# A change to a kernel

A Trainium2 kernel in raw Bass. Each change is traced through the code before it is run; then its result is given, and at the end why.

## The inputs

From the reference program:

~~~python
D_MODEL = 1024
BATCH = 1
SEQ = 512
DEPTH = 2
N_META = 16
MLA_HEADS = 8
Q_LORA = 384
KV_LORA = 256
QK_NOPE = 64
QK_ROPE = 32
V_HEAD = 64
ROPE_THETA = 10000.0
Q_BLOCK = 128
HG_HEADS = 4
HG_KDIM = 128
HG_VDIM = 128
HG_CHUNK = 64
D_FF = 2816
EPS = 1e-6
NEG_BIG = -1e30
F_MIN = 1e-20
MLA_WIDTH = MLA_HEADS * V_HEAD
HG_FWIDTH = HG_HEADS * HG_KDIM
HG_WIDTH = HG_HEADS * HG_VDIM
IN_SPLITS = (Q_LORA, KV_LORA, QK_ROPE, HG_FWIDTH, HG_FWIDTH, HG_WIDTH, HG_WIDTH, D_MODEL, D_MODEL)
D_IN = sum(IN_SPLITS)
DEPTH_2 = 1
SSM_WIDTH = D_MODEL // 2
SSM_GROUP = 16
SSM_GROUPS = SSM_WIDTH // SSM_GROUP
SSM_STATE = 64
N_HEADS = 8
HEAD_DIM = 64
ATTN_WIDTH = N_HEADS * HEAD_DIM
KV_DIM = HEAD_DIM
IDX_HEADS = 4
IDX_DIM = 64
INDEX_TOPK = 256
N_BRANCH = 2
D_FF_2 = -(-8 * D_MODEL // (3 * 256)) * 256
RMS_EPS = 1e-6
DT_MIN = 1e-3
DT_MAX = 1e-1
IN_SIZES = (SSM_WIDTH, ATTN_WIDTH, KV_DIM, KV_DIM, IDX_HEADS * IDX_DIM, IDX_DIM, IDX_HEADS, N_BRANCH * D_MODEL)
def setup_inputs(seed=0):
    out = dict(first_inputs(seed))
    for name, value in second_inputs(seed + 1).items():
        if name != "x":
            out[name + "_2"] = value
    return out
def setup_inputs(seed=0):
    import zlib
    import numpy as np
    out = dict(_drawn_inputs(seed))
    spreads = {}
    factors = {'ffn1_norm': 3.308,
     'mix_norm': 3.058,
     'q_norm': 8.0,
     'kv_norm': 8.0,
     'hg_lb_raw': 2.827,
     'hg_norm': 4.759,
     'ffn2_norm': 3.972,
     'norm1_g_2': 4.723,
     'A_re_2': 64.0,
     'A_im_2': 36.392,
     'log_dt_2': 36.976,
     'B_re_2': 51.296,
     'B_im_2': 51.168,
     'C_re_2': 51.352,
     'C_im_2': 51.816,
     'b_glu_2': 44.317,
     'q_norm_g_2': 8.0,
     'k_norm_g_2': 8.0,
     'idx_k_norm_g_2': 7.672,
     'norm2_g_2': 3.569}
    for name, (base, spread) in spreads.items():
        noise = np.random.default_rng([zlib.crc32(name.encode()), seed]).standard_normal(out[name].shape)
        drawn = base * np.exp(spread * noise) if base else spread * noise
        out[name] = __import__('jax').numpy.asarray(drawn.astype(out[name].dtype))
    for name, factor in factors.items():
        out[name] = (out[name] * factor).astype(out[name].dtype)
    return out
~~~

## The kernel

This version passes the check below. Parts that the changes do not touch are left out, as marked.

~~~python
from contextlib import ExitStack
import itertools
import numpy as np
import concourse.bass as bass
from concourse import mybir
F32 = mybir.dt.float32
F32R = mybir.dt.float32r
I32 = mybir.dt.int32
ALU = mybir.AluOpType
ACT = mybir.ActivationFunctionType
AX = mybir.AxisListType.X
P = 128
D = 1024
KD = D // P
N_META, SEQ = 16, 512
T1 = N_META + SEQ
DEPTH = 2
# ... lines 18 to 38 left out
U_HG = U_UKV + 8
U_GATE = U_HG + 16
U_PROJ = U_GATE + 16
# ... lines 42 to 44 left out
assert LAYER % 4 == 0
# ... lines 46 to 55 left out
assert len(KT1) == LAYER
# ... lines 57 to 59 left out
TT1 = [(0, 16)] + [(16 + 128 * i, 128) for i in range(4)]
# ... lines 61 to 88 left out
def build(nc, a, out):
    with ExitStack() as ctx:
# ... lines 91 to 114 left out
        rstd = at("rstd", [P, T1])
# ... lines 116 to 156 left out
        gate_stored = [ctx.enter_context(nc.semaphore(f"gate_stored{i}")) for i in range(2)]
        S = {n: ctx.enter_context(nc.semaphore(n)) for n in ("apart warm s5v_in gate_sig gates_in split_hi split_done gemm_done evacuated norm_act x_ready ss_done rms_done rstd_ok "
                  "w_prod w_own w_p1 w_read w_free w_gate w_sum w_hi w_lo w_x w_t w_thi w_tlo silu_done a_done ahi_done a_ready sig_done m_done mhi_done m_ready consts_in params_in "
# ... lines 160 to 167 left out
        gscr = nc.dram_tensor("gate_scratch", [2 * KD, P, T1], F32, kind="Internal").ap()
# ... lines 169 to 236 left out
        gates1 = gat[:, :].rearrange("p (m t) -> p m t", t=T1)
        gates2 = gat[:, 0:2 * KD * SEQ].rearrange("p (m t) -> p m t", t=SEQ)
        hgv = [gst[:, 0, :], gst[:, 1, :], negt[:, 0:T1], negt[:, T1:2 * T1]]
        HK4 = 512
        ORDINARY = 2
# ... lines 242 to 251 left out
        class Plan:
            def __init__(self, steps, slices, units):
                self.slices, self.units = slices, units
                self.tiles = [(k, kt, kk) for k, kt in units for kk in range(kt)]
                self.parts, self.done, at = [], [], 0
                for n in range(steps):
                    self.parts.append([])
                    self.done.append([])
                    for x in slices(n):
                        self.parts[-1].append(self.tiles[at:at + x])
                        self.done[-1].append([units.index((k, kt)) for k, kt, kk in self.tiles[at:at + x] if kk == kt - 1])
                        at += x
                assert at == len(self.tiles), (at, len(self.tiles))
            def ends(self, n, slot):
                return self.done[n][slot]
        class PlanHG(Plan):
# ... lines 268 to 276 stand in the diff
        KI, VW, K2, U0, Q0 = 2, 3, 4, 5, 9
        EARLY = 2
        LATE = EARLY + 7
        MORE2 = [(U_GATE2 + g, KD) for g in range(LATE, 16)] + [(U_GLU + j, 4) for j in range(4)] + [(U_PROJ2 + m, 4) for m in range(KD - 2)]
        GELU_AT, GLU_AT, HT_AT = 9, 13, 20
        def slices2(n):
            if n == 0:
                return 8, 3
            if n < 8:
                return 2, 2
            if n < 10:
                return 2, 1
            if n == 10:
                return 6, 3
            if n == 11:
                return 2, 1
# ... lines 293 to 300 left out
        class Attn:
            def __init__(self, tt, name, sets, first=0):
                self.tt, self.first, self.groups = tt, first, len(tt) - first
                self.n = self.groups * HEADS
                self.sets = sets
# ... lines 306 to 314 left out
            def score(self, n):
                return self.sets[n % 2]
            def turned(self, n, x, rows, sz):
                return bank[2][0:rows, x * 128:x * 128 + sz] if x < 4 else self.score(n)[0:rows, 1, 384:384 + sz]
        at1 = [Attn(TT1, f"mla{l}", (aux45, pair[1]), int(l == DEPTH - 1)) for l in range(DEPTH)]
# ... lines 320 to 323 left out
        def mask1(i, c0, c1):
            st, sz = TT1[i]
# ... lines 326 to 332 left out
        def _(sp):
# ... lines 334 to 343 left out
            def ffn(l, ub, gate, up, down, up0, hold=False, fs=None):
                f0, k = 0, ub
                for nf in SEGS:
                    first = ORDINARY if f0 == 0 and fs is not None else 0
                    for j in range(2 * first):
                        load(l, k + 2 * j, cols(gate, l, 0, KD, (f0 + j) * P), KD)
# ... lines 350 to 352 left out
                    with sp.Fori(0, nf // 2 - first) as i:
                        for j in range(2):
                            f, kj = f0 + 2 * first + j, k + 4 * first + 2 * j
                            pair_ = [cols(gate, l, 0, KD, f * P + i * (2 * P)), cols(up, l, 0, KD, up0 + f * P + i * (2 * P))]
# ... lines 357 to 370 left out
            for l in range(DEPTH):
# ... lines 372 to 383 left out
                tiles(l, U_GATE, a["w_in"], 2 * KD, KD, h0 + 2048)
# ... lines 385 to 397 left out
        def _(pool):
            pool.sem_inc(S["gemm_done"], SPL)
            pool.sem_inc(S["evacuated"], PAIRS)
# ... lines 401 to 444 left out
            for l in range(DEPTH):
# ... lines 446 to 452 left out
                run(l, U_GATE, [KD] * 4, 4, 2)
# ... lines 454 to 503 left out
            assert tabs[0] == 8
# ... lines 505 to 511 left out
        def _(pe):
            def gemm(l, k, kt, xs, th, i=0, ready=None, t0=0, sums=None, part=None, alone=False):
# ... lines 514 to 521 left out
                def term(kk, n):
# ... lines 523 to 526 left out
                    if 2 * th == SEQ:
                        return nc.tensor.matmul(pp[:, 0, :], wk, x[:, kk, t0:t0 + SEQ], start=first, stop=last)
                    for h in range(2):
                        mm = nc.tensor.matmul(pp[:, h, 0:th], wk, x[:, kk, t0 + h * th:t0 + (h + 1) * th], start=first, stop=last)
# ... lines 531 to 562 left out
            def winograd(l, k, n, i, fs, th):
# ... lines 564 to 578 left out
                up, gate = (wh[:, s, :], wl[:, s, :]), (wh[:, s1, :], wl[:, s1, :])
# ... lines 580 to 582 left out
                pe.wait_ge(S["w_tlo"], 4 * fs + 4)
# ... lines 584 to 592 left out
                product(1, weights(*gate, HK4), combined(3), lo=(S["split_done"], U(l, k + 1, i) + 1)).then_inc(S["gemm_done"], 1)
# ... lines 594 to 628 left out
            def proj(l, ub, y, th, yr, t0=0):
                with pe.Fori(0, KD // 4) as i:
                    for j in range(4):
                        gemm(l, ub + j, 4, y, th, i, ready=(lambda kk: (S["yo_ready"], yr + kk + 1)) if j == 0 else None, t0=t0)
            def wo(l, ub, th, m0):
                for part in (range(KD - 1), (KD - 1,)):
                    for j in range(2):
                        for kk in part:
                            if j == 0:
                                pe.wait_ge(S["m_ready"], m0 + kk + 1)
# ... lines 639 to 641 left out
            def attention(A, lhs_q, rhs_k, v_of, mask_of, between=None, after=None, tail=None):
                tt, sm = A.tt, A.sem
                ctr = {"r": 0}
                def scores(n):
                    i, h = A.at(n)
                    st, sz = tt[i]
                    K = st + sz
# ... lines 649 to 657 left out
                    for b, c0, c1 in parts:
                        mm = nc.tensor.matmul(b[0:sz, 0:c1 - c0], lhs_q(h, st, sz), rhs_k(h, c0, c1), start=True, stop=mask_of(i, c0, c1)[2] is None)
                        m0, m1, msk = mask_of(i, c0, c1)
                        if msk is not None:
                            mm = nc.tensor.matmul(b[0:sz, m0:m1], identr[:, :] if sz == P else ident[0:sz, 0:sz], msk, start=False, stop=True)
# ... lines 663 to 718 left out
            def v_turns(src, base, tiles=range(len(TT1)), free=None):
                for i in tiles:
                    st, sz = TT1[i]
# ... lines 722 to 729 left out
            for l in range(DEPTH):
# ... lines 731 to 742 left out
                def rotate(u, pa=aux45, src=SG):
                    pe.wait_ge(S["evacuated"], U(l, u) + 1 + PAIRS)
                    for h in range(2):
                        mm = nc.tensor.matmul(pa[:, h, 0:th], rotm, tm(src)[:, h * th:(h + 1) * th], start=True, stop=True)
                    mm.then_inc(S["rot_done"], 1)
                rotate(U_C + 5)
                gemm(l, U_UQ + 4, KQ, (ah, al), th)
                gemm(l, U_UQ + 5, KQ, (ah, al), th)
                for j in range(8):
                    if j == 1:
                        rotate(U_UQ + 4, aux45, GS)
                    if j == 2:
                        rotate(U_UQ + 5, aux67, SG)
                    gemm(l, U_UKV + j, KKV, (ah[:, KQ:KQ + KKV, :], al[:, KQ:KQ + KKV, :]), th,
                         ready=(lambda kk: (S["x_ready"], xb + KD + KQ + kk + 1)) if j == 0 else None)
# ... lines 758 to 764 stand in the diff
                            if kk < 2:
                                continue
                            if kk in (4, 6):
                                v_tiles(kk // 2)
                        gemm(l, k, kt, (xh, xl), th, part=(kk,), alone=True)
                        if n == slot == 0 and kk == KD - 1:
                            v_tiles(4)
                            pe.wait_ge(S["vt_copied"], l * 10 + 4)
                t0, T = real(l)
                def first_gate(x):
                    if x == 0:
                        pe.wait_ge(S["evacuated"], U(l, U_GATE) + PAIRS)
                        gemm(l, U_GATE, KD, (xh, xl), T // 2, t0=t0)
                pe.wait_ge(S["evacuated"], U(l, U_HG) + PAIRS)
                for kk in range(2):
# ... lines 780 to 786 left out
                lv = 0
                for i, (st, sz) in enumerate(TT1):
                    nl = sz.bit_length()
                    for m in range(nl):
                        if m or i == 0:
                            pe.wait_ge(S["kd_ready"], l * LEVELS + lv + 1)
                        if lv >= 2:
                            pe.wait_ge(S["merged_lv"], l * LEVELS + lv - 1)
                        for h in range(HG):
# ... lines 796 to 799 left out
                            mm = nc.tensor.matmul(bank[lv % 2][0:sz, h * 128:h * 128 + n], lt, rt, start=True, stop=True)
                        mm.then_inc(S["lv_done"], 1)
                        if lv in GATE_AT[1:]:
                            gemm(l, U_GATE + GATE_AT.index(lv), KD, (xh, xl), T // 2, t0=t0)
                        lv += 1
                    more_tiles = i < len(TT1) - 1
# ... lines 806 to 815 left out
                    pe.wait_ge(S["merged_lv"], l * LEVELS + lv)
# ... lines 817 to 844 left out
                for x in range(KD):
                    gemm(l, U_PROJ + x, 4, (ah[:, 0:4, :], al[:, 0:4, :]), T // 2, t0=t0,
# ... lines 847 to 852 left out
                proj(l, U_PROJ + KD, (ah[:, 4:8, :], al[:, 4:8, :]), T // 2, l * 8 + 4, t0)
# ... lines 854 to 953 left out
            def more2(n, slot):
                for k, kt, kk in PLAN2.parts[n][slot]:
# ... lines 956 to 973 left out
        def _(act):
# ... lines 975 to 982 left out
            def ahead(l, k, i=0, turns=1):
                kts = KT2 if l is None else KT1 + KT1[:AHEAD]
                if k + AHEAD < len(kts):
                    first = 0 if turns > 1 else 4 * i if isinstance(i, int) else 0
                    n = {kts[k + AHEAD + first + 4 * t] for t in range(turns)}
                    assert len(n) == 1
# ... lines 989 to 992 left out
            def rms(n, T, width, dst, pa=aux45, e=0, f=1.0):
                act.wait_ge(S["ss_done"], n + 1)
                nc.scalar.activation(halves(dst[:, 0:T], T), pa[:, :, 0:T // 2], ACT.Sqrt, scale=1.0 / (width * f * f),
# ... lines 996 to 1015 left out
            def ffn(l, ub, fi, T, nrm, gain, last, hook=None, fs=None, own=None):
# ... lines 1017 to 1020 left out
                for g, nf in enumerate(SEGS):
                    def turn(i, turns, k=k, f0=f0, g=g, tile0=0, early=False):
                        if fs is not None and not early:
                            w_his(l, k + 3, wpair(fs, g, i), i)
                        for j in range(2):
                            n = fi * FT + f0 + j + i * 2
                            if j == 1 and fs is not None and not early:
                                act.wait_ge(S["w_gate"], wpair(fs, g, i) + 1)
                            else:
                                act.wait_ge(S["evacuated"], U(l, k + 2 * j, i) + 1 + PAIRS)
                            nc.scalar.activation(tm(SG, T), tm(GS, T), ACT.Silu).then_inc(S["silu_done"], 1)
                            if j == 0 and fs is not None and not early:
                                act.wait_ge(S["w_prod"], wpair(fs, g, i) * 5 + 6)
                                nc.scalar.activation(tm(SQA)[:, 0:T // 2], wbank[0][:, 0:T // 2], ACT.Copy).then_inc(S["w_p1"], 1)
                            else:
                                ahead(l, k + 2 * j, i, turns)
                            act.wait_ge(S["a_done"], n + 1)
# ... lines 1038 to 1044 stand in the diff
                    peel = nf != KD
                    early = ORDINARY if g == 0 and fs is not None else 0
                    if early:
                        for i in range(early):
                            turn(i, 1, early=True)
                        with act.Fori(0, nf // 2 - early) as i:
                            turn(i, nf // 2 - early, k + 4 * early, f0 + 2 * early, tile0=2 * early)
                    else:
                        with act.Fori(0, nf // 2 - peel) as i:
                            turn(i, nf // 2 - peel)
                    if peel:
                        turn(nf // 2 - 1, 1)
                    k += 2 * nf
                    if g == len(SEGS) - 1:
                        last(l, k, nrm, gain, T)
                    elif hook is not None:
# ... lines 1061 to 1067 left out
            def residual(l, ub, nrm, gain, T):
# ... lines 1069 to 1072 left out
                rms(nrm, T, D, rstd)
            def residual_twice(l, ub, nrm, gain, T):
# ... lines 1075 to 1082 left out
                    ahead(l, ub + m)
                act.wait_ge(S["ss_done"], nrm + 1)
                nc.scalar.activation(halves(rstd2[:, :], T), aux45[:, :, 0:T // 2], ACT.Copy, scale=EPS).then_inc(S["f_var"], 1)
                rms(nrm, T, D, rstd)
            def store(l, ub, nrm, gain, T):
                for m in range(KD):
                    ahead(l, ub + m)
                    act.wait_ge(S["evacuated"], U(l, ub + m) + 1 + PAIRS)
                    act.dma_start(out[m * P:(m + 1) * P, :], hT[:, m, N_META:T1]).then_inc(S["stored"], 16)
            def gate(l, ub, g, T, sets):
                act.wait_ge(S["evacuated"], U(l, ub + g) + 1 + PAIRS)
                if l is None:
                    ins = nc.scalar.activation(gst[:, g % 2, 0:T], gst[:, g % 2, 0:T], ACT.Tanh, scale=0.5)
                else:
                    ins = nc.scalar.activation(gst[:, g % 2, 0:T], gst[:, g % 2, 0:T], ACT.Sigmoid)
                ins.then_inc(S["gate_sig"], 1)
# ... lines 1099 to 1109 stand in the diff
                    nc.scalar.activation(mh[:, m, 0:T], tm(MB[m % 2], T), ACT.Copy).then_inc(S["mhi_done"], 1)
                    ahead(l, ub + m)
            def attention(A, between=None, scale=None):
                tt, sm = A.tt, A.sem
                for n in range(A.n):
                    i, h = A.at(n)
                    st, sz = tt[i]
                    K = st + sz
                    act.wait_ge(sm["max_done"], n + 1)
                    if n >= 2:
                        act.wait_ge(sm["pt_done"], rounds_until(A, n - 2))
                    if K > 512:
                        src, dst = A.score(n)[0:sz, :, 0:K // 2], pbuf[n % 2][0:sz, 0:K].rearrange("p (a t) -> p a t", a=2)
                    else:
                        src, dst = A.score(n)[0:sz, 0, 0:K], pbuf[n % 2][0:sz, 0:K]
                    nc.scalar.activation(dst, src, ACT.Exp, bias=nmx[0:sz, n:n + 1], scale=1.0 if scale is None else scale[0:sz, n:n + 1],
# ... lines 1126 to 1143 left out
            rms(0, T1, D, rstd)
            for l in range(DEPTH):
# ... lines 1146 to 1166 left out
                def hg_inputs(n):
                    for slot in range(2):
                        for q in PLANS[l].ends(n, slot):
                            ahead(l, U_HG + q)
                    if n == PLANS[l].silu:
                        act.wait_ge(S["evacuated"], U(l, U_HG + 8) + PAIRS)
                        for x in (HQ, HGT):
                            for j in range(4):
                                nc.scalar.activation(x[:, j, :], x[:, j, :], ACT.Silu).then_inc(S["hg_act"], 1)
                    if n == PLANS[l].sig:
                        act.wait_ge(S["evacuated"], U(l, U_HG + 12) + PAIRS)
                        for j in range(4):
                            nc.scalar.activation(HK[:, j, :], HF[:, j, :], ACT.Sigmoid, scale=-1.0)
                            nc.scalar.activation(HF[:, j, :], HF[:, j, :], ACT.Sigmoid).then_inc(S["hg_act"], 1)
                attention(at1[l], hg_inputs)
                for i, (st, sz) in enumerate(TT1):
                    act.wait_ge(S["vt_done"], l * 10 + 5 + i + 1)
                    nc.scalar.activation(vtok2[0:sz, i, :], bank[3 - i % 2][0:sz, :], ACT.Copy).then_inc(S["vt_copied"], 1)
                t0, T = real(l)
# ... lines 1186 to 1194 stand in the diff
                                             ACT.Copy).then_inc(S["kht_copied"], 1)
                    else:
# ... lines 1197 to 1205 stand in the diff
                act.wait_ge(S["o_evac"], l * 5 + 5)
                for h in range(HG):
                    nc.scalar.activation(tm(HSQ[h]), HQ[:, h, :], ACT.Square).then_inc(S["hgsq"], 1)
                act.wait_ge(S["hgss"], l + 1)
                nc.scalar.activation(halves(tm(HRMS), T1), aux45[:, :, 0:T1 // 2], ACT.Sqrt,
                                     scale=1.0 / 128, bias=eps[:, 0:1]).then_inc(S["hgrms"], 1)
                ahead(l, U_PROJ)
                ahead(l, U_PROJ + 1)
                for h in range(HG):
                    act.wait_ge(S["yb_in"], l * HG + h + 1)
                    nc.scalar.activation(ah[:, 4 + h, :], tm((A32, SQ)[h % 2]), ACT.Copy).then_inc(S["ybhi"], 1)
                    for x in range(2 if h < HG - 1 else 0):
                        ahead(l, U_PROJ + 2 + 2 * h + x)
                merged(l, U_PROJ + KD, T, l * KD)
                residual(l, U_WO, nb + 3, lambda m: gcur[:, 2 * KD + m:2 * KD + m + 1], T)
                if l < DEPTH - 1:
                    ffn(l, U_F2, l * 2 + 1, T, nb + 4, lambda m: gcur[:, 3 * KD + m:3 * KD + m + 1], residual, None, 1,
                        lambda m: gcur[:, 2 * KD + m:2 * KD + m + 1])
            def s5_tables(g, m):
                if (g, m) == (0, 0):
                    for dst, name in ((Br, "B_re"), (Bi, "B_im"), (Cr, "C_re"), (Ci, "C_im")):
                        act.dma_start(dst.rearrange("p g c -> p (g c)"), a[name]).then_inc(S["s5_par"], 16)
# ... lines 1228 to 1243 left out
            def gates(g0, g1):
                for g in range(g0, g1):
                    gate(None, U_GATE2, g, SEQ, DEPTH)
# ... lines 1247 to 1263 left out
            def relu(n):
                K = 128 * (n // 4 + 2)
# ... lines 1266 to 1321 left out
            gates(0, EARLY)
# ... lines 1323 to 1326 left out
            for b in range(4):
                if b < 3:
                    rows_of_chunk(b + 1)
                gates(EARLY + 2 * b, EARLY + 2 * b + 1)
# ... lines 1331 to 1339 left out
                if b < 3:
                    gates(EARLY + 2 * b + 1, EARLY + 2 * b + 2)
            def s5_out(n):
# ... lines 1343 to 1349 left out
                for slot in range(2 if n else 0):
                    for q in PLAN2.ends(n - 1, slot):
                        if LATE + q < 16:
                            gates(LATE + q, LATE + q + 1)
                    for q in PLAN2.ends(n - 2, slot) if n >= 2 else ():
# ... lines 1355 to 1362 left out
                if n == GLU_AT:
                    for x in range(2):
                        act.wait_ge(gate_stored[x], (DEPTH * KD + KD) * 16)
                    act.wait_ge(S["gemm_done"], U(None, U_GLU) + SPL)
                    act.dma_start(gates2, gscr[:, :, 0:SEQ].rearrange("m p t -> p m t")).then_inc(S["gates_in"], 16)
# ... lines 1368 to 1378 left out
            assert [MORE2[q][0] - U_PROJ2 for n in range(30) for x in range(2) for q in PLAN2.ends(n, x)][-1] == 4
# ... lines 1380 to 1389 left out
        def _(dve):
            step = Seq(dve, S["dve_step"])
            v = nc.vector
            def evac(l, k, dst, scale, th, i=0, alone=False):
                dve.wait_ge(S["gemm_done"], U(l, k, i) + 1 + SPL)
                v.tensor_tensor(halves(dst, th), psum_pair(0 if alone else k, th), halves(scale, th), ALU.mult).then_inc(S["evacuated"], 1)
            def evac_tanh(k, dst, gate):
                dve.wait_ge(S["gemm_done"], U(None, k) + 1 + SPL)
                v.scalar_tensor_tensor(dst, gate, 1.0, psum_pair(k, SEQ // 2).rearrange("p a t -> p (a t)"), ALU.add, ALU.mult).then_inc(S["evacuated"], 1)
# ... lines 1399 to 1405 left out
            def inv_rms(n, T, dst, count=None):
                dve.wait_ge(S["rms_done"], n + 1)
                v.reciprocal(dst[:, 0:T], dst[:, 0:T]).then_inc(S["rstd_ok"], 1)
# ... lines 1409 to 1414 left out
            def residual(l, ub, factor, t0, nrm, gain, T):
                for m in range(KD):
                    add_residual(l, ub + m, m, factor, T)
                    prep(t0 + m, hT[:, m, T1 - T:T1], gain(m), xh[:, m, 0:T], xl[:, m, 0:T], T, m == 0)
                inv_rms(nrm, T, rstd)
            def residual_twice(l, ub, factor, t0, gain, T):
                def tile(m):
                    dve.wait_ge(S["norm_act"], t0 + m + 1)
# ... lines 1423 to 1428 left out
                    for dst, sq in ((SQA, SQ2[m % 2]), (A32, (SG, US)[m % 2])):
                        if m == 0:
                            ins = v.tensor_copy(tm(dst, T), tm(sq, T))
                        else:
                            ins = v.tensor_tensor(tm(dst, T), tm(dst, T), tm(sq, T), ALU.add)
# ... lines 1434 to 1462 left out
            def w_tlo(fs, kk, th):
                dve.wait_ge(S["w_thi"], 4 * fs + kk + 1)
                v.tensor_tensor(wtl(th)[:, :, kk, :], wt32(th)[:, :, kk, :], wth(th)[:, :, kk, :].bitcast(F32), ALU.subtract).then_inc(S["w_tlo"], 1)
            def winograd(l, k, n, i, T):
# ... lines 1467 to 1484 left out
                v.tensor_tensor(tm(GS, T), tm(GS, T), rstd[:, 0:T], ALU.mult).then_inc(S["w_gate"], 1)
                dve.wait_ge(S["w_prod"], n * 5 + 10)
                dve.wait_ge(S["w_read"], n * 3 + 3)
                v.tensor_tensor(tm(US)[:, th:T], d, u4, ALU.add).then_inc(S["w_free"], 1)
                dve.wait_ge(S["w_free"], n + 2)
                v.tensor_tensor(tm(US, T), tm(US, T), rstd[:, 0:T], ALU.mult).then_inc(S["w_own"], 1)
                dve.wait_ge(S["w_own"], n * 3 + 3)
            def ffn(l, ub, fi, T, factor, last, hook=None, fs=None, own=None):
                k, f0, th = ub, 0, T // 2
                apart(dve)
                def activated(n, tile):
                    dve.wait_ge(S["silu_done"], n + 1)
                    v.tensor_tensor(tm(A32, T), tm(SG, T), tm(US, T), ALU.mult).then_inc(S["a_done"], 1)
                    dve.wait_ge(S["ahi_done"], n + 1)
                    fsl = bass.ds(tile, 1)
                    v.tensor_tensor(al[:, fsl, 0:T].rearrange("p o t -> p (o t)"), tm(A32, T),
                                    ah[:, fsl, 0:T].rearrange("p o t -> p (o t)").bitcast(F32), ALU.subtract).then_inc(S["a_ready"], 1)
                for g, nf in enumerate(SEGS):
                    early = ORDINARY if g == 0 and fs is not None else 0
# ... lines 1504 to 1519 stand in the diff
                            if j == 1 and fs is not None:
                                winograd(l, kj, wpair(fs, g, i), i, T)
                            else:
                                if fs is not None:
                                    w_sums(l, kj + 2, wpair(fs, g, i), i)
                                evac(l, kj, tm(GS, T), rstd[:, 0:T], th, i)
                                dve.wait_ge(S["gemm_done"], U(l, kj + 1, i) + 1 + SPL)
                                v.tensor_tensor(halves(tm(US, T), th), psum_pair(kj + 1, th), halves(rstd[:, 0:T], th),
                                                ALU.mult).then_inc(S["evacuated"], 1 if fs is None else 3)
                                dve.wait_ge(S["evacuated"], U(l, kj + 1, i) + 1 + PAIRS)
                            activated(fi * FT + f0 + tile, tile)
                    k += 2 * nf
                    if g < len(SEGS) - 1 and hook is not None:
                        for m in range(KD):
                            add_residual(l, k + m, m, factor, T)
# ... lines 1535 to 1543 left out
            def gate(l, ub, g, T, sets, scale):
                if g >= 2:
                    dve.wait_ge(gate_stored[g % 2], sets * (KD * 16) + g // 2 * 16)
                evac(l, ub + g, gst[:, g % 2, 0:T], scale, T // 2)
            def gated(l, k, m, gates, T):
                if l is None:
                    return evac_tanh(k, gates[:, m, :], gates[:, m, :])
                evac(l, k, gates[:, m, :], gates[:, m, :], T // 2)
            def merged(l, ub, gates, T, m0):
                def lo(m):
                    dve.wait_ge(S["mhi_done"], m0 + m + 1)
                    v.tensor_tensor(ml[:, m, 0:T], tm(MB[m % 2], T), mh[:, m, 0:T].bitcast(F32), ALU.subtract).then_inc(S["m_ready"], 1)
                for m in range(KD):
                    if m >= 2:
                        dve.wait_ge(S["m_ready"], m0 + m - 1)
                    buf = tm(MB[m % 2], T)
                    if l is None:
                        evac_tanh(ub + m, buf, gates[:, KD + m, :])
                    else:
                        evac(l, ub + m, buf, gates[:, KD + m, :], T // 2)
                    dve.wait_ge(S["evacuated"], U(l, ub + m) + 1 + PAIRS)
                    v.tensor_tensor(buf, buf, gates[:, m, :], ALU.add).then_inc(S["m_done"], 1)
# ... lines 1566 to 1568 left out
            def attention(A, out_to, between=None, before=None, scale=None, tail=None):
                tt, sm = A.tt, A.sem
                ctr = {"r": 0}
                def row_max(n):
                    i, h = A.at(n)
                    st, sz = tt[i]
                    K = st + sz
# ... lines 1576 to 1655 left out
            inv_rms(0, T1, rstd)
            for l in range(DEPTH):
# ... lines 1658 to 1665 left out
                for j in range(KQ + KKV):
                    evac(l, U_C + j, ckr[:, j, :], rstd[:, :], th)
# ... lines 1668 to 1681 left out
                evac(l, U_C + 5, tm(SG), rstd[:, :], th)
# ... lines 1683 to 1708 left out
                def v_copies(*tiles):
                    for i in tiles:
                        st, sz = TT1[i]
                        dve.wait_ge(S["vt_done"], l * 10 + i + 1)
                        v.tensor_copy(vtok[0:sz, i, :], bank[3 - i % 2][0:sz, :]).then_inc(S["vt_copied"], 1)
                v_copies(0, 1)
                hg_dst = [x[:, j, :] for x in (HQ, HGT, HF) for j in range(4)] + hgv
                def hg_evac(n, slot):
                    if n == slot == 0:
                        v_copies(2, 3, 4)
                    for q in PLANS[l].ends(n, slot):
                        evac(l, U_HG + q, hg_dst[q], rstd[:, :], th, alone=True)
                def hg_inputs(n):
                    hg_evac(n, 1)
                    if PLANS[l].f <= n < PLANS[l].f + 4:
                        j = n - PLANS[l].f
                        dve.wait_ge(S["hg_act"], l * 12 + 8 + j + 1)
                        step(v.tensor_scalar(HF[:, j, :], HF[:, j, :], pcur[:, 9 + j:10 + j], pcur[:, 5 + j:6 + j], ALU.mult, ALU.add))
                        v.tensor_scalar(HF[:, j, :], HF[:, j, :], 1e-20, None, ALU.max)
                        step(v.tensor_scalar(HK[:, j, :], HK[:, j, :], pcur[:, 9 + j:10 + j], None, ALU.mult))
                attention(at1[l], oT, hg_inputs, lambda n: hg_evac(n, 0))
# ... lines 1730 to 1737 stand in the diff
                    def blk(x, m, st=st, sz=sz):
                        return x[:, :, st:st + sz].rearrange("p h (b m) -> p h b m", m=m)
                    def merge(m, n, sz=sz):
                        dve.wait_ge(S["lv_done"], l * LEVELS + n + 1)
                        if n >= 1:
                            dve.wait_ge(S["merged_lv"], l * LEVELS + n)
                        apart(dve)
                        dst = attnT[0:sz, :, 0:sz]
                        msk = mask_i[0:sz, m:m + 1, 0:sz]
                        src = bank[n % 2][0:sz, :].rearrange("p (h t) -> p h t", h=HG)
                        if m == 0:
                            v.copy_predicated(dst, msk.broadcast_to([sz, HG, sz]), src[:, :, 0:sz]).then_inc(S["merged_lv"], 1)
                        else:
                            hm = 1 << (m - 1)
                            nb_ = sz // (2 * hm)
                            v.copy_predicated(dst.rearrange("p h (b m) -> p h b m", m=2 * hm)[:, :, :, hm:],
# ... lines 1754 to 1758 left out
                    dve.wait_ge(S["kd_ready"], l * LEVELS + lv + 1)
# ... lines 1760 to 1762 left out
                    due(lv)
                    lv += 1
                    for m in range(1, nl):
# ... lines 1766 to 1768 left out
                        if m >= 3:
                            dve.wait_ge(S["lv_done"], l * LEVELS + lv - 1)
                        v.tensor_tensor(qd[m % 2][:, :, 0:sz // 2].rearrange("p h (b m) -> p h b m", m=hm), blk(HQ, 2 * hm)[:, :, :, hm:], fb[:, :, :, hm:], ALU.mult)
                        v.tensor_tensor(blk(kd[m % 2], 2 * hm, 0)[:, :, :, 0:hm], blk(HK, 2 * hm)[:, :, :, 0:hm], sb[:, :, :, 0:hm],
                                        ALU.mult).then_inc(S["kd_ready"], 1)
                        dve.wait_ge(S["kd_ready"], l * LEVELS + lv + 1)
                        due(lv)
                        nb_ = sz // (2 * hm)
                        step(v.tensor_tensor(sb[:, :, :, 0:hm], sb[:, :, :, 0:hm],
                                             fb[:, :, :, 2 * hm - 1:2 * hm].broadcast_to([P, HG, nb_, hm]), ALU.mult))
                        step(v.tensor_tensor(fb[:, :, :, hm:], fb[:, :, :, hm:],
                                             fb[:, :, :, hm - 1:hm].broadcast_to([P, HG, nb_, hm]), ALU.mult))
                        merge(m - 1, lv - 1)
                        lv += 1
                    if i < len(TT1) - 1:
                        v.tensor_tensor(kh[:, :, 0:sz], HK[:, :, st:st + sz], suf[:, :, 0:sz], ALU.mult)
# ... lines 1785 to 1791 stand in the diff
                    if i == 0:
                        v.tensor_copy(Sst[:, :, :], ds).then_inc(S["s_ready"], 1)
                    else:
                        for h in range(HG):
                            ins = v.scalar_tensor_tensor(Sst[:, h, :], Sst[:, h, :], HF[:, h, st + sz - 1:st + sz], ds[:, h, :], ALU.mult, ALU.add)
                        ins.then_inc(S["s_ready"], 1)
                    dve.wait_ge(S["s_ready"], l * 4 + i + 1)
                for j in range(4):
                    dve.wait_ge(S["oth"], l * 4 + j + 1)
                    v.tensor_tensor(al[:, j, t0:T1], oT[:, j, t0:T1], ah[:, j, t0:T1].bitcast(F32), ALU.subtract).then_inc(S["yo_ready"], 1)
                def hg_out(h):
                    dve.wait_ge(S["hgb"], l * HG + h + 1)
                    step(v.tensor_tensor(halves(tm(US), th), (aux67, aux45)[h % 2][:, :, 0:th], halves(HQ[:, h, :], th), ALU.mult))
                    v.scalar_tensor_tensor(tm((A32, SQ)[h % 2]), tm(US), pcur[:, 13:14], HGT[:, h, :], ALU.mult, ALU.mult).then_inc(S["yb_in"], 1)
# ... lines 1806 to 1812 stand in the diff
                        dve.wait_ge(S["hgrms"], l + 1)
                        v.reciprocal(tm(HRMS), tm(HRMS)).then_inc(S["hginv"], 1)
                    if 3 <= x < 7:
# ... lines 1816 to 1821 stand in the diff
                    ffn(l, U_F2, l * 2 + 1, T, 0.5,
                        lambda k: residual(l, k, 0.5, xb + 2 * KD + KQ + KKV, nb + 4, lambda m: gcur[:, 3 * KD + m:3 * KD + m + 1], T),
                        None, 1, lambda m: gcur[:, 2 * KD + m:2 * KD + m + 1])
            n2 = 1 + DEPTH * NORMS
            X2 = KD + DEPTH * TILES
            th = SEQ // 2
            def reduce_angle(x, t):
                step(v.tensor_scalar(t, x, 1.0 / (2 * np.pi), MAGIC, ALU.mult, ALU.add))
                step(v.tensor_scalar(t, t, MAGIC, None, ALU.subtract))
                for part in (TWO_PI_HI, TWO_PI_MID, TWO_PI_LO):
                    step(v.scalar_tensor_tensor(x, t, -part, x, ALU.mult, ALU.add))
                return v.tensor_scalar(x, x, PI_IN, -PI_IN, ALU.min, ALU.max)
            def turns(y, t):
                step(v.tensor_scalar(t, y, MAGIC, MAGIC, ALU.add, ALU.subtract))
                return v.tensor_tensor(y, y, t, ALU.subtract)
            ar, ai = s5v[:, 0:GRP], s5v[:, GRP:2 * GRP]
# ... lines 1838 to 1841 left out
            def discretise():
# ... lines 1843 to 1877 left out
                for dst, (x1, y1), (x2, y2), op in ((cr, (nr, ar), (abi, ai), ALU.add), (ci, (abi, ar), (nr, ai), ALU.subtract)):
# ... lines 1879 to 1881 left out
                    step(v.tensor_tensor(dst, c0_, den, ALU.mult))
# ... lines 1883 to 1885 left out
                for n, (dst, x1, x2, op) in enumerate(((Dr, Br, Bi, ALU.subtract), (Di, Bi, Br, ALU.add))):
                    step(v.tensor_tensor(b_t, x2, cib, ALU.mult))
                    step(v.tensor_tensor(dst, x1, crb, ALU.mult))
                    ins = v.tensor_tensor(dst, dst, b_t, op)
# ... lines 1890 to 1902 left out
            assert next(pieces, None) is None
            dve.wait_ge(S["coef_ok"], 1)
            rstd1 = rstd[:, 0:SEQ]
# ... lines 1906 to 1920 left out
            def gates(g0, g1):
                for g in range(g0, g1):
                    gate(None, U_GATE2, g, SEQ, DEPTH, rstd2[:, :])
            def index_score(n):
                i, h = n // 4 + 1, n % 4
                K = 128 * (i + 1)
# ... lines 1927 to 1961 left out
            for j in range(13):
                evac(None, U_IN2 + j, dsts[j], rstd2[:, :], th)
                if j == 0:
                    inv_rms(n2 - 1, SEQ, rstd, n2 + 1)
# ... lines 1966 to 1982 left out
            gates(0, 1)
# ... lines 1984 to 1987 left out
            gates(1, EARLY)
            for b in range(4):
# ... lines 1990 to 2002 left out
                                ALU.subtract).then_inc(S["st_ok"], 1)
                dve.wait_ge(S["st_ok"], b + 1)
                gates(EARLY + 2 * b, EARLY + 2 * b + 1)
                if b < 3:
                    angles(b + 1)
                    pick(4)
                    gates(EARLY + 2 * b + 1, EARLY + 2 * b + 2)
                else:
                    pick(2)
            def more2(n, slot):
                for q in PLAN2.ends(n, slot):
                    k = MORE2[q][0]
                    if k < U_GLU:
                        gates(k - U_GATE2, k - U_GATE2 + 1)
                    elif k < U_PROJ2:
                        dve.wait_ge(S["gemm_done"], U(None, k) + 1 + SPL)
# ... lines 2019 to 2025 stand in the diff
                pick(1)
                if n == 28:
                    dve.wait_ge(S["oth"], DEPTH * 4 + 2)
                    v.tensor_tensor(al[:, 0:4, 0:384], oT[:, :, 0:384], ah[:, 0:4, 0:384].bitcast(F32), ALU.subtract)
                j = n - GELU_AT + 4
                if 0 <= j < 4:
                    dve.wait_ge(S["y_in"], 64)
                    uv = uT[:, j, :].rearrange("p (c j) -> p j c", j=CH)
                    v.scalar_tensor_tensor(uv, uv, vec[:, V_D + j:V_D + j + 1], yT[:, j, :].rearrange("p (j c) -> p j c", j=CH),
                                               ALU.mult, ALU.add).then_inc(S["gl_in"], 1)
                if GELU_AT + 1 <= n < GELU_AT + 3:
                    for j in range(2 * (n - GELU_AT - 1), 2 * (n - GELU_AT - 1) + 2):
                        dve.wait_ge(S["gl_act"], 2 * j + 2)
                        v.tensor_tensor(al[:, j, 0:SEQ], uT[:, j, :], ah[:, j, 0:SEQ].bitcast(F32), ALU.subtract).then_inc(S["gl_ready"], 1)
                j = n - GLU_AT - 1
# ... lines 2041 to 2051 left out
            def proj_evac(x):
                k = U_PROJ2 + KD - 2 + x
                evac_tanh(k, gates2[:, KD - 2 + x, :], gates2[:, KD - 2 + x, :])
# ... lines 2055 to 2058 left out
            merged(None, U_PROJ2 + KD, gates2, SEQ, DEPTH * KD)
# ... lines 2060 to 2065 left out
def shape_constants():
# ... lines 2067 to 2079 left out
    for lv in range(8):
        half = 1 << lv >> 1
        same = s == t if lv == 0 else (s >> lv == t >> lv) & (s & half == 0) & (t & half != 0)
        c[:, C_MASK + lv * P:C_MASK + (lv + 1) * P] = same
# ... lines 2084 to 2094 left out
def layouts(x):
# ... lines 2096 to 2109 left out
    u, q2, k2, v2, qi, ki, wi, gates = np.split(w, np.cumsum([512, 512, 64, 64, 256, 64, 4]), axis=1)
    f["w_in_2"] = np.concatenate([u, q2, k2, k2, v2, wi, np.zeros((D, 60), w.dtype), qi, ki, ki, gates], axis=1)
# ... lines 2112 to 2137 left out
~~~

## The check

Each version is built for the chip and then run in the instruction-level simulator with its race detector on. The run must end, and the outputs must be finite and agree with the reference within bounds. A version can fail by a data race, a semaphore race, a deadlock, NaN or inf, wrong values, a read of memory that it has not written, or a refusal by the build. The simulator fills memory that was never written with NaN and refuses most reads of bytes that still belong to an earlier tile. The race detector takes semaphore waits and drains, with what follows from them, as order. Queue order serves between TensorE's matmuls and transposes, except in the row-tile case below; on another engine it does not order a compute instruction's write after an earlier compute instruction's read, whatever the distance. It also counts as data races, when nothing orders them, two engines on one PSUM bank and 32-partition quadrant, reads included; two matmuls from different row tiles of one tiling mode into one bank and quadrant; and two Pool instructions in which different Q7 cores both read or both write the same 16 partitions, the cores being counted from each operand's start partition. A wait on an engine's compute instruction covers its earlier compute instructions. Most reads of SBUF or PSUM bytes last written under another tensor's name are refused, padding included.

## Change 1, to the kernel above

~~~diff
--- before.py
+++ after.py
@@ -268,9 +268,10 @@
             def __init__(self, steps, pattern, whole, silu, sig, f):
                 self.silu, self.sig, self.f = silu, sig, f
                 super().__init__(steps, lambda n: (KD, sum(pattern(n))) if n in whole else pattern(n), [(U_HG + q, KD) for q in range(16)])
-        PLANS = (PlanHG(40, lambda n: ((1, 2), (1, 2), (1, 1))[n % 3] if n < 39 else (0, 0), (0, 24, 33), 23, 32, 34),
-                 PlanHG(32, lambda n: (2, 2) if n < 26 else (0, 0), (0, 16, 24), 15, 23, 25))
-        GATE_AT = (0, 3, 5, 7, 9, 11, 14, 16, 18, 20, 23, 25, 27, 30, 32, 35)
+        PLANS = (PlanHG(40, lambda n: ((0, 3), (0, 3), (0, 2))[n % 3] if n < 39 else (0, 0), (0, 24, 33), 23, 32, 34),
+                 PlanHG(32, lambda n: (0, 4) if n < 26 else (0, 0), (0, 16, 24), 15, 23, 25))
+        GATE_AT = (0, 1, 5, 7, 9, 11, 13, 15, 17, 19, 21, 23, 25, 29, 31, 33)
+        OUT_AT = (3,) + GATE_AT[2:] + (35,)
         def real(l):
             return (N_META, SEQ) if l == DEPTH - 1 else (0, T1)
         IN2 = (10, 11, 12, 9, 8, 0, 1, 2, 3, 4, 5, 6, 7)
@@ -758,7 +759,7 @@
                 def v_tiles(*tiles):
                     v_turns(lambda j, st, sz: vT[j][:, st:st + sz], l * 10, tiles)
                 def hg_slice(n, slot):
-                    if n == 1 and slot == 0:
+                    if n == slot == 1:
                         pe.wait_ge(S["vt_copied"], l * 10 + 5)
                     for k, kt, kk in PLANS[l].parts[n][slot]:
                         if n == slot == 0:
@@ -1038,7 +1039,7 @@
                             nc.scalar.activation(ah[:, bass.ds(tile0 + j + i * 2, 1), 0:T].rearrange("p o t -> p (o t)"), tm(A32, T),
                                                  ACT.Copy).then_inc(S["ahi_done"], 1)
                             ahead(l, k + 2 * j + 1, i, turns)
-                            for kk in ((0,), (1, 2), (3,), ())[2 * i + j] if early else ():
+                            for kk in (2 * i + j,) if early else ():
                                 w_thi(fs, kk, T // 2)
                                 if kk < 2:
                                     w_tile(fs, kk + 2, T, own)
@@ -1099,11 +1100,11 @@
                 act.wait_ge(S["gate_sig"], sets * (2 * KD) + g + 1)
                 act.dma_start(gscr[g, :, 0:T], gst[:, g % 2, 0:T]).then_inc(gate_stored[g % 2], 16)
                 ahead(l, ub + g)
-            def gates_back(l, ub, T, dst, sets):
+            def gates_back(l, ub, T, dst, sets, m0):
                 for x in range(2):
-                    act.wait_ge(gate_stored[x], sets * (KD * 16) + KD * 16)
+                    act.wait_ge(gate_stored[x], sets * (KD * 16) + (m0 + KD) // 2 * 16)
                 act.wait_ge(S["gemm_done"], U(l, ub + 2 * KD) + SPL)
-                act.dma_start(dst, gscr[:, :, 0:T].rearrange("m p t -> p m t")).then_inc(S["gates_in"], 16)
+                act.dma_start(dst[:, m0:m0 + KD, :], gscr[m0:m0 + KD, :, 0:T].rearrange("m p t -> p m t")).then_inc(S["gates_in"], 16)
             def merged(l, ub, T, m0):
                 for m in range(KD):
                     act.wait_ge(S["m_done"], m0 + m + 1)
@@ -1186,9 +1187,15 @@
                 lv = g = 0
                 for i, (st, sz) in enumerate(TT1):
                     lv += sz.bit_length()
-                    while g < 2 * KD - 1 and GATE_AT[g + 1] < lv:
+                    while g < 2 * KD - 1 and OUT_AT[g] < lv:
                         gate(l, U_GATE, g, T, l)
                         g += 1
+                    if i == len(TT1) - 1:
+                        assert g == 2 * KD - 1
+                        gates = gates2 if T == SEQ else gates1
+                        gates_back(l, U_GATE, T, gates, l, 0)
+                        gate(l, U_GATE, g, T, l)
+                        gates_back(l, U_GATE, T, gates, l, KD)
                     if i < len(TT1) - 1:
                         act.wait_ge(S["kht_done"], l * 4 + i + 1)
                         nc.scalar.activation(khT[0:sz, :, :], bank[3][0:sz, :].rearrange("p (h k) -> p h k", h=HG),
@@ -1197,9 +1204,6 @@
                         act.wait_ge(S["kq_ready"], l * 5 + i + 1)
                         for j in range(4):
                             nc.scalar.activation(ah[:, j, t0:T1], oT[:, j, t0:T1], ACT.Copy).then_inc(S["oth"], 1)
-                        assert g == 2 * KD - 1
-                        gate(l, U_GATE, g, T, l)
-                        gates_back(l, U_GATE, T, gates2 if T == SEQ else gates1, l)
                     act.wait_ge(S["o_done"], l * 5 + i + 1)
                     nc.scalar.activation(HQ[:, :, st:st + sz], bank[2].rearrange("p (h t) -> p h t", h=HG)[:, :, 0:sz],
                                          ACT.Copy, scale=128 ** -0.5).then_inc(S["o_evac"], 1)
@@ -1504,16 +1508,16 @@
                     for j in range(2 * early):
                         evac(l, k + 2 * j, tm(GS, T), rstd[:, 0:T], th)
                         if j >= 1:
-                            w_tlo(fs, (0, 2, 3)[j - 1], th)
+                            w_tlo(fs, j - 1, th)
                         if j == 1:
                             w_tokens(fs, 1, T, own)
                         evac(l, k + 2 * j + 1, tm(US, T), rstd[:, 0:T], th)
                         dve.wait_ge(S["evacuated"], U(l, k + 2 * j + 1) + 1 + PAIRS)
                         activated(fi * FT + j, j)
-                        if j == 1:
-                            w_tlo(fs, 1, th)
                         if j < 3:
                             w_tokens(fs, (0, 2, 3)[j], T, own)
+                    if early:
+                        w_tlo(fs, 3, th)
                     with dve.Fori(0, nf // 2 - early) as i:
                         for j in range(2):
                             kj, tile = k + 4 * early + 2 * j, 2 * early + j + i * 2
@@ -1730,8 +1734,8 @@
                 t0, T = real(l)
                 gates = gates2 if T == SEQ else gates1
                 def due(lv):
-                    if lv in GATE_AT[1:]:
-                        gate(l, U_GATE, GATE_AT.index(lv) - 1, T, l, rstd[:, t0:T1])
+                    if lv in OUT_AT:
+                        gate(l, U_GATE, OUT_AT.index(lv), T, l, rstd[:, t0:T1])
                 lv = 0
                 for i, (st, sz) in enumerate(TT1):
                     nl = sz.bit_length()
@@ -1785,7 +1789,6 @@
                     v.tensor_tensor(qt[:, :, 0:sz], HQ[:, :, st:st + sz], HF[:, :, st:st + sz], ALU.mult).then_inc(S["kq_ready"], 1)
                     merge(nl - 1, lv - 1)
                     if i == len(TT1) - 1:
-                        gate(l, U_GATE, 2 * KD - 1, T, l, rstd[:, t0:T1])
                         continue
                     dve.wait_ge(S["ds_done"], l * 4 + i + 1)
                     ds = bank[3].rearrange("p (h v) -> p h v", h=HG)
@@ -1806,7 +1809,7 @@
                 def hg_lo(h):
                     dve.wait_ge(S["ybhi"], l * HG + h + 1)
                     v.tensor_tensor(al[:, 4 + h, :], tm((A32, SQ)[h % 2]), ah[:, 4 + h, :].bitcast(F32), ALU.subtract).then_inc(S["yo_ready"], 1)
-                dve.wait_ge(S["gates_in"], l * 16 + 16)
+                dve.wait_ge(S["gates_in"], l * 32 + 16)
                 for x in range(KD):
                     gated(l, U_PROJ + x, x, gates, T)
                     if x == 0:
@@ -1816,6 +1819,7 @@
                         hg_lo(x - 3)
                     if 2 <= x < 6:
                         hg_out(x - 2)
+                dve.wait_ge(S["gates_in"], l * 32 + 32)
                 merged(l, U_PROJ + KD, gates, T, l * KD)
                 residual(l, U_WO, 1.0, xb + KD + KQ + KKV, nb + 3, lambda m: gcur[:, 2 * KD + m:2 * KD + m + 1], T)
                 if l < DEPTH - 1:
@@ -2019,7 +2023,7 @@
                         v.tensor_copy(halves(glu[k - U_GLU], th), psum_pair(k, th)).then_inc(S["evacuated"], 1)
                     else:
                         if k == U_PROJ2:
-                            dve.wait_ge(S["gates_in"], DEPTH * 16 + 16)
+                            dve.wait_ge(S["gates_in"], DEPTH * 32 + 16)
                         gated(None, k, k - U_PROJ2, gates2, SEQ)
             def s5_out(n):
                 more2(n, 1)
~~~

### Trace

1. Hunks in order.
- PLANS: per-step tile counts move from slot 0 to slot 1. GATE_AT is renumbered and OUT_AT is new (HG level numbers for gate gemms and evacuations).
- `hg_slice`: the `vt_copied` wait moves from n=1 slot 0 to n=1 slot 1.
- ACT `ffn`: order of `w_thi`/`w_tile` in the early turns.
- `gates_back`: takes `m0`, moves half of `gscr` into half of `gates`, and increments `gates_in` by 16 per call.
- ACT HG loop: gates follow OUT_AT. Two `gates_back` calls surround the last gate, before the `kq_ready` wait.
- DVE `ffn`: order of `w_tlo`.
- DVE `due`: uses OUT_AT, and the trailing gate 15 call is removed.
- DVE: waits on `gates_in` at l*32+16 and l*32+32; the second block waits at DEPTH*32+16.

2. PLANS totals. Layer 0: 13 groups of 3+3+2 = 104, plus 3 whole units of 8 = 128 = 16*8. Layer 1: 26*4 + 24 = 128. The builder assert holds. Ends of units: at n=0 slot 0 brings 8 and slot 1 brings 3, n=1 slot 1 reaches 14, n=2 slot 1 reaches 16. Middle: before n=24 there are 64+8 = 72 tiles, so slot 0 again completes one whole unit. In layer 1, before n=16 there are 72, and before n=24 there are 112. Every unit ends in the same (n, slot) as before, so `ends` for ACT and DVE is unchanged.

3. Does the later `vt_copied` wait expose bank[3] or `vtok`? DVE `hg_evac(0, 0)` does `v_copies(2, 3, 4)` before evacuating unit 0. PE's n=0 slot 1 starts unit 1 in the same pair, so it needs unit 0's evacuation, and a wait on that covers the earlier DVE copies. The wait line inside `gemm` is left out, but the shared pair requires it. No fault shows here.

4. GATE_AT has 16 entries. OUT_AT = 3,5,7,9,11,13,15,17,19,21,23,25,29,31,33,35, also 16. Levels per tile: 0-4, 5-12, 13-20, 21-28, 29-36. PE gate 1 runs at level 1 and gate 2 at level 5, where it reuses gate 0's pair; DVE evacuates gate 0 at `due(3)`, before `kd_ready` for level 4. Middle: gate 7 is computed at 15 and evacuated at 17; gate 9 (computed at 19) needs 7 evacuated. Last: gate 15 is computed at 33 and evacuated at 35; it needs gate 13, evacuated at 31. Each evacuation comes after its gemm in level order.

5. Can `gst` reuse lock up? DVE gate g waits for the store of g-2. ACT takes gates by tile: i=0: gate 0; i=1: 1-4; i=2: 5-8; i=3: 9-11; i=4: 12-14. DVE gate 7 (level 17) needs ACT gate 5 in i=2, gate 11 (level 25) needs gate 9 in i=3, gate 14 (level 33) needs gate 12 in i=4. Each is reachable once the previous tile's output is done. `assert g == 2 * KD - 1` holds with g=15. The value of AHEAD is left out; nothing printed shows the weights of gate 1 missing at level 1.

6. First `gates_back(…, 0)`: it waits for `gate_stored[x]` >= sets*128 + 64, that is gates 0-7. Could gate 8's store fill that count early? DVE evacuates gate 8 only after `gate_stored[0]` reaches 4*16 = 64, and ACT stores it only after that evacuation. Gate 9 does the same on `gate_stored[1]`. This count is sound. The `gemm_done` wait covers gate 15's gemm, the last gate read of xh and xl; where `gat` lies is left out. ACT holds nothing DVE or PE needs at that point, because gate 13 is already stored.

7. Now the two loads. `act.dma_start(dst[:, m0:m0 + KD, :], ...).then_inc(S["gates_in"], 16)` is issued with m0=0 and then m0=8. Between them ACT executes `gate(l, U_GATE, 15)` and waits for `evacuated`, `gate_sig`, `gate_stored[x]` and `gemm_done`. Does any of these follow the first load's completion? `evacuated` and `gate_sig` come from DVE and ACT work that never waits on `gates_in`. `gate_stored` counts the stores. `gemm_done` is PE's. None does, so both loads can be in flight together.

8. Would the common ACT queue order them? The Trainium skill's DMA page says that completion is not FIFO per issuing engine, that each load posts its increments from up to 16 independent engines, and that two DMAs in flight on one semaphore can satisfy a wait before the first has landed. DVE's first wait is `dve.wait_ge(S["gates_in"], l * 32 + 16)`. For l=0 it is 16: load 0 alone, load 1 alone, or a mixture can meet it. DVE then runs `gated(l, U_PROJ + x, x, gates, T)` on `gates[:, 0..7]`, which only load 0 writes. So different increments can meet the wait, and the read it protects is unordered too.

9. Could another wait hide this? Before that wait DVE has gone through `oth`, which ACT raises after issuing both loads, but issue is not completion. The later `l * 32 + 32` comes after the eight `gated` calls, too late for them. In the passing code one load of 16 met one wait of 16. In the second block only one load follows 64 completed counts, so DEPTH*32+16 = 80 is unambiguous.

10. The `w_tlo` order: ACT makes thi 0,1,2,3 in turns 0..3, and tiles 2 and 3 in turns 0 and 1, before their thi. DVE takes lo 0,1,2 at j=1,2,3, then 3 after ACT's turn 3, whose `a_done` is already given. Four increments still meet PE's 4*fs+4. The bodies of `w_tile` and `w_tokens` are left out; no cycle shows.

11. ACT's gate 15 now precedes the `kq_ready` wait. DVE evacuates it at level 35 without needing `oth`, so this closes.

12. Weighing: plans, levels, slots and store counts hold. The fault is the shared `gates_in`, with a threshold of 16 while two unordered increments of 16 are outstanding. It arises in layer 0 on every schedule the detector considers. The values may well be right in the simulated timing, because load 0 is issued much earlier. The semaphore finding comes at the wait, ahead of the unordered read behind it. The forecast is a semaphore race on `gates_in`.

Verdict before the run: it fails with a semaphore race (chance of passing: 8 in 100).

### Result

The version passed the check. It also gave the right result on a Trainium2 chip.

## Why change 1 passed

A near version failed with a data race:

~~~text
RaceCondition: Single-core race (core 0)
WRITE(gst_78) without proper synchronization with prior op READ(gst_78) which is PE instruction #4751, but this WRITE is only synchronized with PE instructions through #4750.
Prior Instruction I-8022 :  PE Matmult out=[dt.float32@aux67_set+512:[[1024, 16], [1, 128]]] in=[dt.float32@con_65_set:[[2931, 128], [1, 128]], dt.float32@gst_78_set:[[1056, 128], [1, 16]]] start_tensor_calc=True stop_tensor_calc=True is_transpose=True tile_size=(128, 32) tile_position=(0, 0) 
[cut]
~~~

From that version to this one:

~~~diff
--- before.py
+++ after.py
@@ -272,5 +272,5 @@
                  PlanHG(32, lambda n: (0, 4) if n < 26 else (0, 0), (0, 16, 24), 15, 23, 25))
         GATE_AT = (0, 1, 5, 7, 9, 11, 13, 15, 17, 19, 21, 23, 25, 29, 31, 33)
-        OUT_AT = GATE_AT[1:] + (35,)
+        OUT_AT = (3,) + GATE_AT[2:] + (35,)
         def real(l):
             return (N_META, SEQ) if l == DEPTH - 1 else (0, T1)
~~~

The place where the near version broke is the first gate written into `gst`. `hgv` keeps HG value rows in `gst[:, 0, :]` and `gst[:, 1, :]`, and PE transposes them before the levels. Gate 0 is evacuated into `gst[:, 0, 0:T]`.

In the near version `OUT_AT = GATE_AT[1:] + (35,)` starts at 1. `due(1)` comes before `merge(m - 1, lv - 1)`, so DVE had not yet waited for any of this layer's `lv_done`. The message names the transposing read of `gst_78`, PE #4751, 16 columns wide, with the write ordered only through #4750. Likely DVE's wait for the attention's last transposes gave that cover; the lines that place them are left out.

`OUT_AT = (3,) + GATE_AT[2:] + (35,)` moves the write past `merge(0, 0)`, whose `lv_done` wait covers PE's earlier transposes. The rule that a wait on an engine's compute instruction covers its earlier compute instructions comes from the check.

`gates_in` also holds. Gate 15's store follows the first load on ACT, and the second load waits for `gate_stored[1]` at full count. By the Trainium skill's DMA page, each engine's increment lands after all its earlier writes. Both transfers have 128 partitions outermost, so all 16 engines serve each. The first load has therefore landed before the second is issued. Whether the detector reasons this way is not shown.

The trace in hindsight. Step 7 went wrong. It says "`gate_stored` counts the stores" and then "None does, so both loads can be in flight together". It did not ask which store the second call waits for. With m0=8 the threshold is `(m0 + KD) // 2 * 16` = 128 above the layer's base, which needs gate 15's store, issued after load 0 on the same queue. The DMA page's strongly ordered increment then puts load 0's writes and increments first on every engine.

Step 8 took the page's "not FIFO" and shared-semaphore warnings, which concern DMAs in flight together, and skipped this wait between them. Its claims that load 1 alone or a mixture can meet the first wait, and that the read behind it is unordered, are false. Step 9 looked only at DVE's waits, so it missed ACT's wait between the loads, which comes before ACT raises `oth`. Step 12's "two unordered increments of 16" and its forecast are false too.

Step 4 checked only gemm against evacuation. It never asked who still reads `gst` before `due(3)`, although `hgv` and the `lv_done` wait in `merge` are printed.

To carry over. When two DMAs share a semaphore, check whether the second is issued only after a full-count wait on a DMA queued behind the first on the same engines. When an evacuation is moved earlier, check the last reader of the buffer's previous contents.
